# A change to a kernel

A Trainium2 kernel in raw Bass. Each change is traced through the code before it is run; then its result is given, and at the end why.

## The inputs

From the reference program:

~~~python
D_MODEL = 1024
BATCH = 1
SEQ = 1024
DEPTH = 2
QBLOCK = 128
WINDOW = 128
EPS = 1e-6
ROPE_THETA = 10000.0
MLA_HEADS = D_MODEL // 128
MLA_Q_RANK = D_MODEL // 4
MLA_KV_RANK = D_MODEL // 8
MLA_NOPE = 64
MLA_ROPE = 32
MLA_V = 64
SWA_HEADS = D_MODEL // 128
SWA_KV_HEADS = SWA_HEADS // 4
SWA_HEAD_DIM = 64
FOX_HEADS = D_MODEL // 64
FOX_HEAD_DIM = 64
FOX_WIDTH = FOX_HEADS * FOX_HEAD_DIM
FORGET_BIAS_INIT = 2.0
EVEN_WIDTH = MLA_HEADS * MLA_V + SWA_HEADS * SWA_HEAD_DIM
EVEN_SPLITS = (MLA_Q_RANK, MLA_KV_RANK, MLA_ROPE, SWA_HEADS * SWA_HEAD_DIM,
               SWA_KV_HEADS * SWA_HEAD_DIM, SWA_KV_HEADS * SWA_HEAD_DIM, EVEN_WIDTH)
ODD_SPLITS = (FOX_WIDTH, FOX_WIDTH, FOX_WIDTH, FOX_HEADS, FOX_WIDTH)
N_EVEN = (DEPTH + 1) // 2
N_ODD = DEPTH // 2
DEPTH_2 = 1
MIX_WIDTH = D_MODEL
MLSTM_WIDTH = D_MODEL // 2
MLSTM_HEADS = 4
MLSTM_HEAD_DIM = MLSTM_WIDTH // MLSTM_HEADS
CHUNK = 64
CONV_WIDTH = 4
POOL_WIDTH = MIX_WIDTH - MLSTM_WIDTH
MEM_LEN = 256
def setup_inputs(seed=0):
    out = dict(first_inputs(seed))
    for name, value in second_inputs(seed + 1).items():
        if name != "x":
            out[name + "_2"] = value
    return out
def setup_inputs(seed=0):
    import zlib
    import numpy as np
    out = dict(_drawn_inputs(seed))
    spreads = {}
    factors = {'e_g_in': 3.056,
     'e_g_q_a': 8.0,
     'e_g_kv_a': 8.0,
     'e_sinks': 36.514,
     'b_i_2': 64.0,
     'head_norm_g_2': 4.912,
     'router_bias_2': 2.912,
     'ln_moe_b_2': 2.853,
     'o_g_in': 8.0,
     'o_b_f': 5.364,
     'pool_scale_2': 3.677}
    for name, (base, spread) in spreads.items():
        noise = np.random.default_rng([zlib.crc32(name.encode()), seed]).standard_normal(out[name].shape)
        drawn = base * np.exp(spread * noise) if base else spread * noise
        out[name] = __import__('jax').numpy.asarray(drawn.astype(out[name].dtype))
    for name, factor in factors.items():
        out[name] = (out[name] * factor).astype(out[name].dtype)
    return out
~~~

## The kernel

This version passes the check below. Parts that the changes do not touch are left out, as marked.

~~~python
from contextlib import ExitStack
import concourse.bass as bass
from concourse import mybir
F32 = mybir.dt.float32
BF16 = mybir.dt.bfloat16
I32 = mybir.dt.int32
U32 = mybir.dt.uint32
ALU = mybir.AluOpType
ACT = mybir.ActivationFunctionType
AXX = mybir.AxisListType.X
MUL, ADD, SUB, MAX, MIN = ALU.mult, ALU.add, ALU.subtract, ALU.max, ALU.min
S = 1024
D = 1024
NT = 8
# ... lines 15 to 36 left out
C_TI = 896
# ... lines 38 to 42 left out
KW = 256
class Event:
    def __init__(self, sem, base=0):
        self.sem, self.base, self.n = sem, base, 0
    def block(self, n):
        at = self.n
        self.n += n
        return at
    def again(self, n=0):
        at = self.block(n)
        return Event(self.sem, self.base + at)
class Waits:
# ... lines 55 to 60 left out
    def wait_ge(self, event, value):
        if value > self.seen.get(id(event), 0):
            self.eng.wait_ge(event.sem, event.base + value)
            self.seen[id(event)] = value
class Chain:
    def __init__(self, eng, sem):
        self.eng, self.sem, self.n = eng, sem, 0
# ... lines 68 to 72 left out
def program(nc, x, positions, e_g_in, e_w_in, e_g_q_a, e_w_q_up, e_g_kv_a, e_w_kv_up, e_sinks, e_w_out,
# ... lines 74 to 78 left out
    with ctx:
        def event(name):
            return Event(ctx.enter_context(nc.semaphore(name)))
        vec, act, pe, pool, sync = nc.vector, nc.scalar, nc.tensor, nc.gpsimd, nc.sync
        A = ctx.enter_context(nc.sbuf_tensor("arena", [128, 52920], F32))
# ... lines 84 to 87 left out
        PUT = ctx.enter_context(nc.sbuf_tensor("places", [128, 32], I32))
        stacks = ctx.enter_context(nc.sbuf_tensor("stacks", [128, 52], F32))
        STACK, STACK2 = stacks[:, 0:16], stacks[:, 16:52]
        FLG = ctx.enter_context(nc.sbuf_tensor("flag", [128, 1], I32))
        posi = ctx.enter_context(nc.sbuf_tensor("posi", [128, 8], I32))
        x1 = nc.dram_tensor("x1_scratch", (S, D), F32).ap()
        x2 = nc.dram_tensor("x2_scratch", (S, D), F32).ap()
# ... lines 95 to 100 stand in the diff
            a = top[0]
            top[0] += int(words)
            assert top[0] <= 52920, top[0]
            return A[:, a:a + int(words)]
        HT = area(32 * KW).rearrange("p (k s) -> p k s", k=8)
        OT = area(32 * KW).rearrange("p (k s) -> p k s", k=8)
        WR = [area(16 * KW) for _ in range(4)]
        X0 = top[0]
        XB = [area(4 * KW) for _ in range(3)]
        SCR = area(60 * KW)
        CST = area(C_N)
# ... lines 112 to 114 left out
        def scr(kb, words):
            return SCR[:, int(kb * KW):int(kb * KW) + words]
        def bank(b, n=1):
            return PS[:, 512 * b:512 * (b + n)]
        def cols(buf, t):
            return buf[:, :, 128 * t:128 * t + 128]
        def tiled(buf, k):
            return buf.rearrange("p (k c) -> p k c", k=k)
# ... lines 123 to 167 left out
        V = Waits(vec)
        C = Waits(act)
        P = Waits(pe)
        G = Waits(pool)
        Y = Waits(sync)
# ... lines 173 to 176 left out
        xn_done, x_turned = event("tile_normed"), event("tile_turned")
        ht_a, ht_v = event("turned_out_by_act"), event("turned_out_by_dve")
        proj_done, res_done = event("projected"), event("added")
        d_x = [event(f"x_landed_{i}") for i in range(3)]
        d_sx = [event(f"x_stored_{i}") for i in range(3)]
        d_sn = [event(f"normed_stored_{i}") for i in range(2)]
# ... lines 183 to 193 left out
        def load(dst, src, event):
            sync.dma_start(dst, src, allow_slow_non_contiguous=True).then_inc(event.sem, 16)
# ... lines 196 to 217 left out
        for e in (sq_done, eps_done, pow_done, xn_done, ht_a, ht_v):
# ... lines 219 to 223 left out
        def sp_entry():
            wi = e_w_in[0]
            load(XB[0], x[0][0:128, :], d_x[0])
            load(GN, row(e_g_in[0]), d_ge)
# ... lines 228 to 236 left out
            for t in range(3, NT):
                Y.wait_ge(xn_done, t - 2)
# ... lines 239 to 311 left out
        def pe_entry():
            P.wait_ge(d_c, 16)
            for i in range(NT + 2):
                if i == 1:
                    P.wait_ge(const_done, 3)
                if i < NT:
                    P.wait_ge(xn_done, i + 1)
# ... lines 319 to 339 left out
        def act_entry_squares(t):
            C.wait_ge(d_x[t % 3], 16 * (t // 3 + 1))
            C.wait_ge(x_turned, 2 * t - 2)
            act.activation(XN[t % 2], XB[t % 3], ACT.Square, scale=1.0 / 32.0,
                           accum_out=ent[t % 3][:, 0:1]).then_inc(sq_done.sem, 1)
        def act_entry():
            act_entry_squares(0)
            act_entry_squares(1)
            for i in range(NT + 2):
                if i >= 2:
# ... lines 350 to 354 left out
                    act.activation(cn[:, 256:384], lb[:, 256:384], ACT.Square, scale=128.0 ** -0.5,
                                   accum_out=s[:, 1:2]).then_inc(lat_sq.sem, 1)
                if i < NT:
                    C.wait_ge(x_turned, 2 * i + 1)
                    act.activation(HT[:, 0:4, 128 * i:128 * i + 128], tiled(bank(4), 4), ACT.Copy).then_inc(ht_a.sem, 1)
# ... lines 360 to 366 left out
        def dve_entry_norm(t):
            V.wait_ge(pow_done, t + 1)
            vec.scalar_tensor_tensor(XN[t % 2], XB[t % 3], ent[t % 3][:, 2:3], GN, MUL, MUL).then_inc(xn_done.sem, 1)
# ... lines 370 to 461 left out
        def act_queries():
            meet(C, entry_over)
            for i in range(NT + 1):
# ... lines 465 to 467 left out
                if i < NT:
# ... lines 469 to 473 left out
                    act.activation(VM[:, i, :], gb, ACT.Copy, scale=0.5).then_inc(v_out.sem, 1)
                if i >= 1:
                    t = i - 1
                    C.wait_ge(q_turned, 2 * t + 1)
                    act.activation(QT8[0:96, 0:4, 128 * t:128 * t + 128], tiled(bank(4)[0:96, :], 4),
                                   ACT.Copy).then_inc(qt_a.sem, 1)
# ... lines 480 to 510 left out
        class Pairs:
# ... lines 512 to 544 left out
            def turned(self, eng, key):
# ... lines 546 to 596 left out
        def act_pairs(st, exponentials, filler):
            for s in range(st.n + 1):
                if s < st.n:
                    exponentials(s)
                if s >= 1:
                    for dst, src in turned_out(st, C, s - 1, 0):
                        act.activation(dst, src, ACT.Copy).then_inc(pt_a.sem, 1)
                filler(s)
                if s >= 1:
                    for dst, src in turned_out(st, C, s - 1, 1):
                        act.activation(dst, src, ACT.Copy).then_inc(pt_a.sem, 1)
                    if s % 4 == 0 and st.by_act(("o", s // 4 - 1)):
                        st.turned(C, ("o", s // 4 - 1))
                        C.wait_ge(og_done, st.og + s // 4 - 1)
                        act.activation(st.GRT, bank(5), ACT.Copy).then_inc(pt_a.sem, 1)
# ... lines 612 to 643 left out
        def act_gate(src, u, free):
            C.wait_ge(gate_done, free)
            act.activation(GE[u % 2][:, 0:128], src, ACT.Tanh, scale=0.5).then_inc(f_a.sem, 1)
# ... lines 647 to 740 left out
        def act_mla_exponentials(s):
            n, a8 = 128 * (s % 8 + 1), at8[s % 6]
            for h in range(2):
# ... lines 744 to 747 left out
                act.activation(mla.weights(s, h)[:, 0:n], bank(2 * h, 2)[:, 0:n], ACT.Exp, bias=a8[:, h:h + 1],
                               accum_out=a8[:, 2 + h:3 + h]).then_inc(ex_done.sem, 1)
# ... lines 750 to 815 left out
        def act_swa_unit(unit, b):
# ... lines 817 to 824 left out
            elif kind == "v":
                act.activation(VS[:, j, :], bank(b)[:, 0:128], ACT.Copy, scale=0.5).then_inc(f_a.sem, 1)
# ... lines 827 to 902 left out
        def act_swa():
# ... lines 904 to 906 left out
            for s in range(32 + 3):
                if s < 32:
# ... lines 909 to 911 left out
                    for h in range(2):
                        act.activation(sw3[:, h, lo:256], sw3[:, h, lo:256], ACT.Exp, bias=a8[:, h:h + 1],
                                       accum_out=a8[:, 4 + h:5 + h])
# ... lines 915 to 1017 left out
        def act_out_squares(st, i, stored):
# ... lines 1019 to 1022 left out
            act.activation(XN[i % 2], XB[i % 3], ACT.Square, scale=1.0 / 32.0,
                           accum_out=ent[i % 3][:, 0:1]).then_inc(sq_done.sem, 1)
# ... lines 1025 to 1038 left out
        class PairStep:
# ... lines 1040 to 1055 left out
            def rows(self, t, k):
                return OT[:, 4 * k:4 * k + 4, 128 * t:128 * t + 128]
            def bank(self, p, i):
                return bank((7 * (p - self.first) + i) % 4)
# ... lines 1060 to 1092 left out
        def pe_out_pairs(st, names, before, more=None, ahead=None, late={}, begun=0, behind=None, turned=None):
# ... lines 1094 to 1132 left out
        def act_pairs_rms(st, before, stored, made=0, ahead=None):
# ... lines 1134 to 1150 left out
        def act_pairs_ln(st, before, xb, ahead=None, between=None, behind=None):
# ... lines 1152 to 1201 left out
        def dve_pairs_rms(st, names, before, xb, gains, made=0):
# ... lines 1203 to 1241 left out
        def pool_pairs(st, names, before, xb, root_of, last=None):
# ... lines 1243 to 1335 left out
        NLK = tiled(XB[2][:, 0:128], 8)
# ... lines 1337 to 1467 left out
        def pe_fox_unit(unit, ks=range(8)):
# ... lines 1469 to 1476 left out
        def act_fox_unit(unit):
# ... lines 1478 to 1480 left out
            act.activation((QF, KF)[j][0][:, 512 * n:512 * n + 512], fox_bank(unit), ACT.Copy,
                           scale=(0.125, 1.0)[j]).then_inc(ring_a.sem, 1)
# ... lines 1483 to 1688 left out
        def act_fox_scores(u, blocks):
            p, g = u // 2, u % 2
            for b, h in blocks:
                if b < 4 * g:
# ... lines 1693 to 1695 left out
                    act.activation(sx(g, h, b, 0)[:, 0, :], fox_bank(("s", u, b, h)), ACT.Identity,
                                   bias=NLK[:, b, 2 * p + h:2 * p + h + 1]).then_inc(ring_a.sem, 1)
# ... lines 1698 to 1914 left out
            def bank(self, key):
                i = self.of[key][0]
                if self.first is not None:
                    return bank(self.first if i == 0 else 6 + (i - 1) % 2)
                return bank(6 + i % 2)
# ... lines 1920 to 1950 left out
        PSC = stats(4)
# ... lines 1952 to 2065 left out
        def act_mix_tanh(h, w):
            C.wait_ge(conv_done, 2 * h + w + 1)
            C.wait_ge(silu_done, 2 * h + w)
            act.activation(EX, CV[h % 2][w], ACT.Tanh, scale=0.5).then_inc(conv_exp.sem, 1)
        def act_mix_qk(h, w, n):
# ... lines 2071 to 2073 left out
            act.activation(zb[:, 3 + 512 * n:515 + 512 * n], mix.bank(("qk"[w], h, n)), ACT.Copy).then_inc(f_a.sem, 1)
        def act_mix_vo(h, t):
# ... lines 2076 to 2080 left out
            act.activation(VO[h % 2][:, t, 130:258], zb[:, 128:256], ACT.Tanh, scale=0.5).then_inc(f_a.sem, 1)
# ... lines 2082 to 2154 left out
        def act_mix_gates_1():
# ... lines 2156 to 2160 left out
            act.activation(EXg, EXg, ACT.Ln, bias=1.0).then_inc(gate_act.sem, 1)
# ... lines 2162 to 2282 left out
        def act_mix_turned(i):
            h, t = i // 8, i % 8
            C.wait_ge(hn_turned, i + 1)
            act.activation(OT[:, h, 128 * t:128 * t + 128], bank(4)[:, 0:128], ACT.Copy).then_inc(hn_out.sem, 1)
        def act_mixer():
# ... lines 2288 to 2305 left out
            for s in range(32 + 1):
                if s < 32:
                    h, t = s // 8, s % 8
                    C.wait_ge(em_mask, s + 1)
                    act.activation(EM[s % 4], EM[s % 4], ACT.Exp, bias=GC[:, t, h:h + 1]).then_inc(em_exp.sem, 1)
# ... lines 2311 to 2417 left out
        def act_pools(s):
            for piece in POOLS.get(s, ()):
                if piece[0] == "u":
# ... lines 2421 to 2426 left out
                    act.activation(UP[1 - g % 2][:, 512 * n:512 * n + 512], mix.bank(piece), ACT.Copy).then_inc(f_a.sem, 1)
                else:
                    g = piece[1]
                    C.wait_ge(z_done, 24)
                    for n in range(2):
                        mix.made(C, ("pm", g, n))
                        act.activation(OT[:, 4 + g, 512 * n:512 * n + 512], mix.bank(("pm", g, n)), ACT.Identity,
                                       scale=PSC[:, g:g + 1]).then_inc(f_a.sem, 1)
# ... lines 2435 to 2455 left out
        lnst = [stats(18) for _ in range(3)]
# ... lines 2457 to 2464 left out
        def sp_out_ln(st, src, *dst, late=None):
            for t in range(NT):
                if t == NT - 1 and late is not None:
                    late()
                Y.wait_ge(xn_done, st.xn + t + 1)
                for d in dst:
                    sync.dma_start(d[128 * t:128 * t + 128, :], XN[t % 2]).then_inc(d_sn[t % 2].sem, 16)
                if t + 3 < NT:
                    load_tile(src, t + 3, st)
        def dve_layer_norm(st, t, gains, stored, per):
# ... lines 2475 to 2477 left out
            if t >= 2:
                V.wait_ge(d_sn[t % 2], stored[t % 2] + per * (t // 2))
# ... lines 2480 to 2482 left out
            if t == NT - 1:
                vec.scalar_tensor_tensor(xn[:, 0:512], xn[:, 0:512], s[:, 15:16], BN_L[:, 0:512], MUL,
                                         ADD).then_inc(xn_half.sem, 1)
                vec.scalar_tensor_tensor(xn[:, 512:1024], xn[:, 512:1024], s[:, 15:16], BN_L[:, 512:1024], MUL,
                                         ADD).then_inc(xn_done.sem, 1)
            else:
                vec.scalar_tensor_tensor(xn, xn, s[:, 15:16], BN_L, MUL, ADD).then_inc(xn_done.sem, 1)
        def dve_pairs_ln(st, names, before, gains, stored, per=16):
            meet(V, before)
            for name in names:
                landed(V, name)
            dve_pair_right(st)
            for p in range(4):
                dve_pair(st, p, 1)
                dve_pair(st, p, 2)
                if p:
                    dve_turned(st, 2 * p - 2)
                dve_pair(st, p, 3)
                if p:
                    dve_turned(st, 2 * p - 1)
                dve_pair(st, p, 4)
                V.wait_ge(res_done, st.res + 2 * p + 1)
                dve_layer_stats(lnst[2 * p % 3], XB[2 * p % 3])
                dve_layer_norm(st, 2 * p, gains, stored, per)
                dve_pair(st, p, 5)
                dve_pair(st, p, 6)
                V.wait_ge(res_done, st.res + 2 * p + 2)
                dve_layer_stats(lnst[(2 * p + 1) % 3], XB[(2 * p + 1) % 3])
                dve_layer_norm(st, 2 * p + 1, gains, stored, per)
            dve_turned(st, 7)
# ... lines 2513 to 2555 left out
        cross_over = over(ox_a, ox_v, px_a, px_v, xo_done, xv_done, px_turned)
# ... lines 2557 to 2590 left out
        def act_cross_quad(n):
            C.wait_ge(qx_made, 7 * n + 1)
            act.activation(cross_places(n)[0], bank(7 * n % 4), ACT.Copy, scale=1.0 / 16.0).then_inc(qx_first.sem, 1)
# ... lines 2594 to 2661 left out
        def pe_cross():
# ... lines 2663 to 2679 left out
            for s in range(NT + 2):
# ... lines 2681 to 2688 left out
                for c in CROSS_VALUES.get(s, ())[:2]:
# ... lines 2690 to 2696 left out
                for c in CROSS_VALUES.get(s, ())[2:]:
# ... lines 2698 to 2710 left out
        def act_cross_values(g, c):
            if c % 2 == 0:
                C.wait_ge(xv_done, 8 * g + c + 1)
                act.activation(OT[:, c, 512 * g:512 * g + 512], bank(6), ACT.Copy).then_inc(ox_a.sem, 1)
# ... lines 2715 to 2718 left out
        def act_cross_memory():
            for t in range(2):
                for half in range(2):
                    C.wait_ge(mem_turned, 2 * t + half + 1)
                    act.activation(MT[:, 4 * half:4 * half + 4, 128 * t:128 * t + 128], tiled(bank(4 + half), 4),
                                   ACT.Copy).then_inc(mem_a.sem, 1)
        def act_cross_keys(j, c):
            xu.made(C, ("k", j, c))
            act.activation(KX[:, 4 * j + c, :], xu.bank(("k", j, c))[:, 0:256], ACT.Copy).then_inc(f_a.sem, 1)
# ... lines 2728 to 2731 left out
        def act_cross():
# ... lines 2733 to 2739 left out
            for s in range(NT + 2):
                for c in CROSS_VALUES.get(s, ())[:2]:
                    act_cross_values(*c)
                if 1 <= s <= NT:
                    t = s - 1
                    C.wait_ge(px_turned, 2 * t + 1)
                    act.activation(HT[:, 0:4, 128 * t:128 * t + 128], tiled(bank(4), 4), ACT.Copy).then_inc(px_a.sem, 1)
                if s < NT:
# ... lines 2748 to 2750 left out
                    for h in range(4):
                        m = act.activation(PX[s % 2][:, 256 * h:256 * h + 256], sc[:, 256 * h:256 * h + 256], ACT.Exp,
                                           bias=e[:, h:h + 1], accum_out=e[:, 4 + h:5 + h])
                    m.then_inc(xe_done.sem, 1)
                for c in CROSS_VALUES.get(s, ())[2:]:
                    act_cross_values(*c)
        def dve_cross():
# ... lines 2758 to 2766 left out
            for s in range(NT + 2):
# ... lines 2768 to 2771 left out
                for c in CROSS_VALUES.get(s, ())[:2]:
# ... lines 2773 to 2784 left out
                        m = vec.tensor_scalar(w, w, e[:, 8 + h:9 + h], None, MUL)
                    m.then_inc(xo_done.sem, 1)
                for c in CROSS_VALUES.get(s, ())[2:]:
                    dve_cross_values(*c)
        out4 = PairStep(False, w_o4, [scr(24, 2048), scr(32, 2048), scr(2, 2048)],
# ... lines 2790 to 2796 stand in the diff
        RS = [OT[:, n, 0:512] for n in range(2)]
        RBs = scr(0.5, 16)
        IO = scr(0.5625, 128)
        d_r = d_aug[3].again()
        WD = [scr(24, 2048), scr(32, 2048)]
        d_d = [d.again() for d in d_aug[0:2]]
# ... lines 2803 to 2806 left out
        def load_down(e):
            load_k(tiled(WD[e % 2], 2), w_down_2[0][ORDER[e]], d_d[e % 2])
        def sp_out4():
# ... lines 2810 to 2812 left out
            meet(Y, cross_over)
            for d, n in x3_stored:
                Y.wait_ge(d, n)
            load(GN_L, row(ln_x_g_2[0]), d_g)
            load(BN_L, row(ln_x_b_2[0]), d_g)
            for t in range(3):
                load_tile(x3, t, out4)
            load(WF[:, :, 0:16], router_w_2.rearrange("(k p) c -> p k c", p=128), d_r)
            load(RBs, row(router_bias_2), d_r)
            load(IO, cst[:, C_N:C_N + 128], d_r)
            def first_down():
# ... lines 2824 to 2830 stand in the diff
            P.wait_ge(d_r, 48)
            if t == 3:
                pe_shares(4, bank(7), WF, 0)
            elif t == 5:
                pe_route_sum(0, range(4))
            elif t == 6:
# ... lines 2837 to 2839 left out
            elif t == 7:
# ... lines 2841 to 2849 left out
        def act_route_most():
            act_shares(5, RS[1], bank(7), 0, 384)
            C.wait_ge(r_done, 7)
            act.activation(SCO[:, 0:112], bank(6)[:, 0:112], ACT.Exp, scale=-1.0).then_inc(r_exp.sem, 1)
# ... lines 2854 to 2867 left out
        GSL, WHO = rt(32), rt(32)
# ... lines 2869 to 2879 left out
        def act_route():
            act_shares(6, RS[1], bank(4), 384, 512)
            C.wait_ge(r_done, NT)
            act.activation(SCO[:, 112:128], bank(5)[:, 112:128], ACT.Exp, scale=-1.0).then_inc(r_exp.sem, 1)
            C.wait_ge(r_lo, 1)
            act.activation(tiled(WHERE, 16)[:, :, 32:64], tiled(BLK, 16), ACT.Identity,
                           scale=CST[:, C_TI:C_TI + 1]).then_inc(r_lo.sem, 1)
# ... lines 2887 to 2904 left out
        def dve_route():
# ... lines 2906 to 2911 left out
            for i_ in range(2):
                vs(vec.tensor_scalar(HIC[:, 8 * i_:8 * i_ + 8], CST[:, C_TI:C_TI + 8], CST[:, C_TI:C_TI + 1], -float(S),
# ... lines 2914 to 3006 left out
            vec.tensor_scalar(IDX[:, :], WHO, float(S), None, ADD).then_inc(r_index.sem, 1)
            vs(vec.scalar_tensor_tensor(GSL, WHO, 0.0, KIND, ALU.is_ge, MUL))
            vs.done()
            vec.scalar_tensor_tensor(PUT[:, :], WHO, float(S), GSL, ADD, ADD).then_inc(r_index.sem, 1)
# ... lines 3011 to 3033 left out
        def dve_slot_gates():
# ... lines 3035 to 3046 left out
            vec.tensor_reduce(GSL, bank(6)[:, 0:96].rearrange("p (i c) -> p c i", c=32), AXX, ADD).then_inc(gs_done.sem, 1)
# ... lines 3048 to 3051 left out
        OTf = [OT[:, k, :] for k in range(8)]
        XG = OTf[0:4]
        XT = [tiled(A[:, 12288 + 2048 * i:12288 + 2048 * i + 8 * NS], 8) for i in range(2)]
        d_xg = [event(f"rows_landed_{i}") for i in range(4)]
        d_put = event("rows_added_to_tokens")
        xg_turned, xt_a, xt_v = event("rows_turned"), event("rows_out_by_act"), event("rows_out_by_dve")
        gu_half, gu_done, ge_exp, ht_done = event("gate_projected"), event("up_projected"), event("gate_tanh"), event("hidden")
        dn_done, ys_a, ys_v = event("down_projected"), event("down_out_by_act"), event("down_out_by_dve")
# ... lines 3060 to 3063 left out
        def column(i):
            e = ORDER[2 * (i // 3)]
            return (2 * e, 2 * (e + 4), 2 * e + 1)[i % 3]
        def gather(j):
            c = block_of(j)
            G.wait_ge(xg_turned, 2 * (j - 3))
            pool.indirect_dma_start(out=XG[j % 4], out_offset=None, in_=x4,
# ... lines 3071 to 3136 stand in the diff
            G.wait_ge(eps_done, n_eps + u + 1)
# ... lines 3138 to 3148 stand in the diff
        def pool_unit_put(u):
            c = unit_column(u)
# ... lines 3151 to 3167 stand in the diff
            for d, n in x4_stored:
                G.wait_ge(d, n)
            meet(G, out4_over)
            G.wait_ge(r_index, 1)
# ... lines 3172 to 3234 stand in the diff
                P.wait_ge(xt_a, j)
                P.wait_ge(xt_v, j)
            turn_tile(XG[j % 4], xg_turned, turned_bank(j), turned_bank(j) + 1)
        def turned_bank(j):
            return 2 if j == 1 else 4
        def pe_moe_down(x):
# ... lines 3241 to 3244 left out
            P.wait_ge(ys_v, i - 1)
# ... lines 3246 to 3251 left out
            m.then_inc(dn_done.sem, 1)
            if x % 2:
                i += 1
                P.wait_ge(ys_a, min(i - 1, 21))
                P.wait_ge(ys_v, i - 1)
# ... lines 3257 to 3262 left out
                m.then_inc(dn_done.sem, 1)
        def pe_moe():
# ... lines 3265 to 3269 left out
            for x in range(17):
                y = x // 2
                if x < 16:
# ... lines 3273 to 3282 left out
                    m.then_inc(gu_done.sem, 1)
# ... lines 3284 to 3290 left out
        def moe_turned(eng, copy, j, k0, src, done):
            y = j // 3
            if j % 3 == 1:
                eng.wait_ge(gu_done, 2 * y)
                for side in range(2):
                    m = copy(XT[side][:, k0:k0 + 4, 128:192], tiled(src, 4)[:, :, 64 * side:64 * side + 64])
            else:
                x = 2 * y + j % 3 // 2
                eng.wait_ge(gu_done, x - 1)
                m = copy(XT[x % 2][:, k0:k0 + 4, 0:128], tiled(src, 4))
            m.then_inc(done.sem, 1)
        def act_moe_turned(j):
            C.wait_ge(xg_turned, 2 * j + 1)
            moe_turned(C, lambda dst, src: act.activation(dst, src, ACT.Copy), j, 0, bank(turned_bank(j)), xt_a)
# ... lines 3305 to 3310 left out
        def act_moe():
# ... lines 3312 to 3315 left out
            for x in range(17):
                if x < 16:
                    C.wait_ge(gu_half, x + 1)
                    C.wait_ge(ht_done, x - 1)
                    act.activation(GEX[x % 2], bank(0)[:, 0:2 * NS], ACT.Tanh, scale=0.5).then_inc(ge_exp.sem, 1)
                for u in units_at(x, "gated"):
# ... lines 3322 to 3324 left out
                for u in units_at(x, "turned"):
                    act_unit(u)
                for i in moe_downs(x):
                    if i < 21:
                        c = column(i)
                        C.wait_ge(dn_done, i + 1)
                        C.wait_ge(gs_done, 1)
                        C.wait_ge(d_put, 48 * ((i - 3) // 3 + 1))
                        act.activation(YS[i % 3][:, 0:512], bank((2, 6)[i % 2]), ACT.Identity,
# ... lines 3334 to 3340 stand in the diff
            moe_turned(V, vec.tensor_copy, j, 4, bank(turned_bank(j) + 1), xt_v)
        def dve_moe():
            meet(V, out4_over)
            for j in range(2):
                dve_moe_turned(j)
            dve_slot_gates()
            for x in range(17):
                if x < 16:
# ... lines 3349 to 3352 left out
                    for u in units_at(x, "gated"):
                        dve_unit(u)
                    V.wait_ge(gu_done, x + 1)
                    V.wait_ge(dn_done, 3 * ((x - 3) // 2 + 1))
# ... lines 3357 to 3359 left out
                for u in units_at(x, "turned"):
                    dve_unit(u)
                for i in moe_downs(x):
                    if i < 21:
                        c = column(i)
                        V.wait_ge(dn_done, i + 1)
                        V.wait_ge(d_put, 48 * ((i - 3) // 3 + 1))
                        vec.tensor_scalar(YS[i % 3][:, 512:1024], bank((3, 7)[i % 2]), GSL[:, c:c + 1], None, MUL).then_inc(ys_v.sem, 1)
# ... lines 3368 to 3383 stand in the diff
        fb_z, fb_h, fb_t, fb_tc, fb_y, fb_add, fb_x = (
            e.again() for e in (proj_done, ht_done, xg_turned, xt_a, dn_done, res_done, ge_exp))
        fb_mean, fb_sq, fb_eps, fb_pow, fb_xn = (e.again() for e in (mean_known, last_sq, eps_done, pow_done, xn_done))
        fb_end, fb_st, fb_step, fb_x4 = event("all_summed"), event("all_stored"), event("all_step"), event("all_tokens_landed")
        vf = Chain(vec, fb_step.sem)
        gw3 = v3(GWt, 16)
# ... lines 3390 to 3396 stand in the diff
            Y.wait_ge(gu_done, 16)
            Y.wait_ge(dn_done, 24)
            load(OT, x4.rearrange("(t p) c -> p t c", p=128), fb_x4)
            for e in range(16):
# ... lines 3401 to 3408 left out
        def pe_all():
            for e in range(16):
                wb, wd = tiled(WR[e % 2], 8), tiled(WD[e % 2], 2)
                P.wait_ge(fb_w[e % 2], 48 * (e // 2 + 1))
                for t in range(NT):
                    i = 8 * e + t
                    P.wait_ge(fb_h, i - 1)
                    if i == 0:
                        P.wait_ge(ys_a, 21)
                        P.wait_ge(ys_v, 24)
# ... lines 3419 to 3434 left out
        def act_all():
            for i in range(128):
                C.wait_ge(fb_z, i + 1)
                C.wait_ge(fb_t, i - 1)
                act.activation(HS[i % 2][:, 256:512], bank(6 + i % 2)[:, 0:256], ACT.Exp, scale=-1.0).then_inc(fb_x.sem, 1)
                C.wait_ge(fb_t, i + 1)
                C.wait_ge(fb_y, i - 1)
                act.activation(HF[i % 2], bank(4 + i % 2)[:, 0:256], ACT.Copy).then_inc(fb_tc.sem, 1)
            C.wait_ge(fb_add, 128)
            for t in range(NT):
                C.wait_ge(fb_xn, t)
                C.wait_ge(fb_sq, t)
                act.activation(XB[2], OTf[t], ACT.Copy, scale=-1.0 / D, accum_out=lnst[0][:, 1:2]).then_inc(fb_mean.sem, 1)
                C.wait_ge(fb_mean, t + 1)
                act.activation(XB[2], OTf[t], ACT.Square, bias=lnst[0][:, 1:2], accum_out=lnst[0][:, 2:3]).then_inc(fb_sq.sem, 1)
        def pool_all():
            for t in range(NT):
                G.wait_ge(fb_eps, t + 1)
                root(lnst[0][:, 4:5], lnst[0][:, 3:4]).then_inc(fb_pow.sem, 1)
        def dve_all():
# ... lines 3455 to 3470 left out
            for t in range(NT):
                a, o = lnst[0], HT[:, t, :]
                V.wait_ge(fb_mean, t + 1)
                vf(vec.scalar_tensor_tensor(o, OTf[t], a[:, 1:2], XB[0], ADD, MUL))
                V.wait_ge(fb_sq, t + 1)
                vec.tensor_scalar(a[:, 3:4], a[:, 2:3], 1.0 / D, LN_EPS / ALPHA ** 2, MUL, ADD).then_inc(fb_eps.sem, 1)
                V.wait_ge(fb_pow, t + 1)
                vf.done()
                vec.scalar_tensor_tensor(o, o, a[:, 4:5], XB[1], MUL, ADD).then_inc(fb_xn.sem, 1)
            V.wait_ge(fb_xn, NT)
            vec.memset(GSL, 0.0).then_inc(fb_end.sem, 1)
        def all_end(eng):
            eng.wait_ge(fb_end, 1)
# ... lines 3484 to 3490 stand in the diff
            sp_fox_first()
            sp_out1()
            sp_fox()
            sp_out2()
# ... lines 3495 to 3499 left out
        def pe_program():
# ... lines 3501 to 3504 left out
            pe_out_pairs(out1, ("out 1a", "out 1b"), swa_nearly_over, ahead=pe_fox_ahead, behind=pe_fox_behind, begun=1,
                         late={(1, 0): lambda: meet(P, swa_over)})
            pe_fox()
            pe_out_pairs(out2, out2_names, fox_nearly_over, ahead=pe_mixer_ahead, behind=pe_mixer_behind,
                         late={(1, 3): lambda: P.wait_ge(res_done, out2.res + 2), (2, 0): lambda: P.wait_ge(st_out, 16)})
            pe_mixer()
            pe_out_pairs(out3, ("out 3a", "out 3b"), mix_used, ahead=pe_cross_ahead,
                         late={(0, 1): pe_mix_last_30, (0, 3): pe_mix_last_31, (3, 0): lambda: P.wait_ge(hn_out, 32),
                               (3, 5): lambda: pe_cross_memory(0), (3, 6): lambda: pe_cross_memory(1)},
                         turned=lambda: P.wait_ge(mem_a, 4))
            pe_cross()
            pe_out_pairs(out4, ("out 4a", "out 4b"), cross_over, pe_route)
            pe_route_slots()
            pe_moe()
        def act_program():
# ... lines 3520 to 3529 left out
            act_pairs_ln(out4, cross_over, x_out4, act_route_most, act_route_ahead)
            act_route()
            act_moe()
        def dve_program():
# ... lines 3534 to 3536 left out
            dve_swa()
            dve_pairs_rms(out1, ("out 1a", "out 1b"), swa_over, x_out1, g_out1 + 16)
            dve_fox()
            dve_pairs_rms(out2, out2_names, fox_over, x_out2, g_out2 + 16, 1)
# ... lines 3541 to 3547 stand in the diff
            pool_entry()
            pool_pairs(out1, ("out 1a", "out 1b"), swa_nearly_over, x_out1, pool_rms_root, lambda: meet(G, swa_over))
            pool_fox()
            pool_rms_root(out2, 0)
# ... lines 3552 to 3556 left out
            pool_pairs(out4, ("out 4a", "out 4b"), cross_over, x_out4, pool_ln_root)
# ... lines 3558 to 3603 left out
def kernel(**inputs):
# ... lines 3605 to 3610 left out
    for name in _INS:
        a = _np.ascontiguousarray(inputs[name])
        arrays[f"in_{name}_dram"] = a
        args.append(nc.dram_tensor(f"in_{name}_dram", a.shape, _mybir.dt.from_np(a.dtype), kind="ExternalInput").ap())
    a = constants()
    arrays["in_tables_dram"] = a
    args.append(nc.dram_tensor("in_tables_dram", a.shape, _mybir.dt.from_np(a.dtype), kind="ExternalInput").ap())
    args.append(nc.dram_tensor("out_0_dram", (1, S, D), F32, kind="ExternalOutput").ap())
# ... lines 3619 to 3621 left out
~~~

## The check

Each version is built for the chip and then run in the instruction-level simulator with its race detector on. The run must end, and the outputs must be finite and agree with the reference within bounds. A version can fail by a data race, a semaphore race, a deadlock, NaN or inf, wrong values, a read of memory that it has not written, or a refusal by the build. The simulator fills memory that was never written with NaN and refuses most reads of bytes that still belong to an earlier tile.

## Change 1, to the kernel above

~~~diff
--- before.py
+++ after.py
@@ -95,6 +95,7 @@
         x3 = nc.dram_tensor("x3_scratch", (S, D), F32).ap()
         x4 = nc.dram_tensor("x4_scratch", (S, D), F32).ap()
         x5 = nc.dram_tensor("x5_scratch", (S, D), F32).ap()
+        x6 = nc.dram_tensor("x6_scratch", (S, D), F32).ap()
         decay_rows = nc.dram_tensor("decay_scratch", (4, S), F32).ap()
         top = [0]
         def area(words):
@@ -2790,7 +2791,7 @@
                         [[scr(10 + 6 * i + 2 * j, 512) for j in range(3)] for i in range(2)], [scr(22, 512), scr(40, 512), scr(42, 512)])
         g_out4 = d_g.block(32)
         x_out4 = x_block()
-        s_out4 = [d.block(32 * 4) for d in d_sn]
+        s_out4 = [d.block(48 * 4) for d in d_sn]
         x4_stored = over(*d_sn)
         r_done = event("routed")
         out4_over = over(res_done, xn_done, ht_a, ht_v, x_turned, r_done) + out4.over
@@ -2824,7 +2825,7 @@
                 Y.wait_ge(out4.made, 28)
                 load_down(0)
                 load_down(1)
-            sp_out_ln(out4, x3, x4, x5, late=first_down)
+            sp_out_ln(out4, x3, x4, x5, x6, late=first_down)
             load_expert(2)
             load_expert(3)
         def pe_route(t):
@@ -3071,66 +3072,73 @@
                                     in_offset=bass.IndirectOffsetOnAxis(ap=IDX[:, c:c + 1].bitcast(U32), axis=0),
                                     bounds_check=S - 1, oob_is_err=False
                                     ).then_inc(d_xg[j % 4].sem, 16)
-        UNITS = NT + 6
+        UNITS = NT + 9
         mean_known, last_sq, last_gain = event("mean_known"), event("last_squares"), event("last_gained")
         n_eps, n_pow, n_xn = eps_done.block(UNITS), pow_done.block(UNITS), xn_done.block(UNITS)
         mean_known.block(UNITS)
         last_sq.block(UNITS)
-        d_in = [d.again() for d in (*d_x, *d_sn)] + [event(f"sum_landed_{t}") for t in range(5, NT)]
-        d_out = event("output_stored")
+        d_in = [d.again() for d in (*d_x, d_sn[0])]
+        d_out, d_written = d_sn[1].again(), event("rows_written")
         for d_ in d_xg:
             d_.block(96)
-        d_base = [d.again() for d in d_xg] + [event(f"last_rows_landed_{i}") for i in range(2)]
+        landed_b = [event(f"last_rows_landed_{i}") for i in range(5)]
+        d_base = landed_b[0:3] + [d.again() for d in d_xg] + landed_b[3:5]
         FREE = [[WR[turns[i]][:, 1024 * k:1024 * k + 1024] for k in range(4)] for i in range(3)]
+        hole = A[:, 12288:16384].rearrange("p (a b) -> p a b", a=2)[:, :, 1536:2048]
         def unit(u):
-            if u < NT:
-                return FREE[0][u] if u < 4 else scr(56, 1024) if u == 4 else FREE[1][u - 5]
-            return FREE[2][u - NT] if u < NT + 3 else OTf[u - NT - 3]
+            if u < 4:
+                return hole if u % 2 else tiled(scr(56, 1024), 2)
+            place = FREE[0][u - 4] if u < NT else FREE[1 + (u - NT) // 3][(u - NT) % 3] if u < NT + 6 else OTf[u - NT - 6]
+            return tiled(place, 2)
+        def rows(u):
+            return unit(u).rearrange("p a b -> p (a b)")
         def unit_column(u):
-            return column(u - NT + 18)
+            return column(u - NT + 15)
         def units_at(x, place):
-            return {(13, "turned"): (0, 1), (14, "gated"): (3,), (14, "turned"): (4,), (15, "gated"): (7,)}.get((x, place), ())
+            return {(10, "gated"): (0,), (10, "turned"): (1,), (12, "gated"): (2,), (12, "turned"): (3,), (13, "gated"): (4,),
+                    (13, "turned"): (5,), (14, "gated"): (7,), (14, "turned"): (8,)}.get((x, place), ())
         def units_behind(i):
-            return {18: (2,), 19: (5,), 20: (6,)}.get(i, ())
+            return {18: (6,), 19: (9,), 20: (10,)}.get(i, ())
         def load_unit(t):
-            load(unit(t), x5[128 * t:128 * t + 128, :], d_in[t])
+            load(unit(t), tiled(x5[128 * t:128 * t + 128, :], 2), d_in[t % 4])
         def store_unit(t):
             Y.wait_ge(xn_done, n_xn + t + 1)
-            sync.dma_start(out[0][128 * t:128 * t + 128, :], unit(t)).then_inc(d_out.sem, 16)
+            sync.dma_start(tiled(out[0][128 * t:128 * t + 128, :], 2), unit(t)).then_inc(d_out.sem, 16)
         def act_unit(u):
             a = lnst[u % 3]
             if u < NT:
-                C.wait_ge(d_in[u], 16)
-            elif u < NT + 3:
+                C.wait_ge(d_in[u % 4], 16 * (u // 4 + 1))
+            elif u < NT + 6:
                 C.wait_ge(d_base[u - NT], 16)
             else:
-                C.wait_ge(ys_v, u - NT + 19)
+                C.wait_ge(ys_v, u - NT + 16)
             C.wait_ge(xn_done, n_xn + u - 2)
             C.wait_ge(last_sq, u)
-            act.activation(XB[2], unit(u), ACT.Copy, scale=-1.0 / D, accum_out=a[:, 1:2]).then_inc(mean_known.sem, 1)
+            act.activation(tiled(XB[2], 2), unit(u), ACT.Copy, scale=-1.0 / D, accum_out=a[:, 1:2]).then_inc(mean_known.sem, 1)
             C.wait_ge(mean_known, u + 1)
-            act.activation(XB[2], unit(u), ACT.Square, bias=a[:, 1:2], accum_out=a[:, 2:3]).then_inc(last_sq.sem, 1)
+            act.activation(tiled(XB[2], 2), unit(u), ACT.Square, bias=a[:, 1:2], accum_out=a[:, 2:3]).then_inc(last_sq.sem, 1)
         def dve_unit_gain(u):
             a = lnst[u % 3]
             V.wait_ge(d_g, g_moe + 32)
             V.wait_ge(last_sq, u + 1)
             vec.tensor_scalar(a[:, 3:4], a[:, 2:3], 1.0 / D, LN_EPS / ALPHA ** 2, MUL, ADD).then_inc(eps_done.sem, 1)
-            vec.scalar_tensor_tensor(unit(u), unit(u), a[:, 1:2], XB[0], ADD, MUL).then_inc(last_gain.sem, 1)
+            vec.scalar_tensor_tensor(unit(u), unit(u), a[:, 1:2], tiled(XB[0], 2), ADD, MUL).then_inc(last_gain.sem, 1)
         def dve_unit_out(u):
             V.wait_ge(pow_done, n_pow + u + 1)
             V.wait_ge(last_gain, u + 1)
-            vec.scalar_tensor_tensor(unit(u), unit(u), lnst[u % 3][:, 4:5], XB[1], MUL, ADD).then_inc(xn_done.sem, 1)
+            vec.scalar_tensor_tensor(unit(u), unit(u), lnst[u % 3][:, 4:5], tiled(XB[1], 2), MUL, ADD).then_inc(xn_done.sem, 1)
         def dve_unit(u):
             dve_unit_gain(u)
-            if u:
+            if u >= NT and u not in (NT, NT + 3):
                 dve_unit_out(u - 1)
+            if u < NT or u == NT + 2:
+                dve_unit_out(u)
         def dve_rows_added(i):
-            c, z = column(i), unit(i - 21 + NT + 3)
+            c, z = column(i), unit(i - 15 + NT)
             V.wait_ge(dn_done, i + 1)
-            V.wait_ge(d_base[i - 18], 16)
+            V.wait_ge(d_base[i - 15], 16)
             for h in range(2):
-                m = vec.scalar_tensor_tensor(z[:, 512 * h:512 * h + 512], bank((2, 6)[i % 2] + h), GSL[:, c:c + 1],
-                                             z[:, 512 * h:512 * h + 512], MUL, ADD)
+                m = vec.scalar_tensor_tensor(z[:, h], bank((2, 6)[i % 2] + h), GSL[:, c:c + 1], z[:, h], MUL, ADD)
             m.then_inc(ys_v.sem, 1)
         def pool_unit_root(u):
             a = lnst[u % 3]
@@ -3138,11 +3146,11 @@
             root(a[:, 4:5], a[:, 3:4]).then_inc(pow_done.sem, 1)
         def pool_unit_rows(u):
             c = unit_column(u)
-            if u < NT + 3:
-                G.wait_ge(gu_done, 15)
+            if u < NT + 6:
+                G.wait_ge(gu_done, 14 + (u - NT) // 3)
             else:
                 G.wait_ge(xg_turned, 48)
-            pool.indirect_dma_start(out=unit(u), out_offset=None, in_=x5[0:S, :],
+            pool.indirect_dma_start(out=rows(u), out_offset=None, in_=x6,
                                     in_offset=bass.IndirectOffsetOnAxis(ap=IDX[:, c:c + 1].bitcast(U32), axis=0),
                                     bounds_check=S - 1, oob_is_err=False
                                     ).then_inc(d_base[u - NT].sem, 16)
@@ -3151,17 +3159,17 @@
             if u < NT + 3:
                 G.wait_ge(d_out, 128)
             else:
-                G.wait_ge(d_put, 384)
+                G.wait_ge(d_written, 48 * ((u - NT) // 3))
             G.wait_ge(xn_done, n_xn + u + 1)
             pool.indirect_dma_start(out=out[0], out_offset=bass.IndirectOffsetOnAxis(
-                ap=PUT[:, c:c + 1].bitcast(U32), axis=0), in_=unit(u), in_offset=None,
-                bounds_check=S - 1, oob_is_err=False).then_inc(d_put.sem, 16)
+                ap=PUT[:, c:c + 1].bitcast(U32), axis=0), in_=rows(u), in_offset=None,
+                bounds_check=S - 1, oob_is_err=False).then_inc(d_written.sem, 16)
         def pool_put(i):
             c = column(i)
             G.wait_ge(ys_a, i + 1)
             G.wait_ge(ys_v, i + 1)
             G.wait_ge(d_put, 48 * (i // 3))
-            pool.indirect_dma_start(out=x5, out_offset=bass.IndirectOffsetOnAxis(
+            pool.indirect_dma_start(out=x5 if i < 12 else x6, out_offset=bass.IndirectOffsetOnAxis(
                 ap=PUT[:, c:c + 1].bitcast(U32), axis=0), in_=YS[i % 3], in_offset=None,
                 bounds_check=S - 1, oob_is_err=False, compute_op=ADD).then_inc(d_put.sem, 16)
         def pool_moe():
@@ -3172,63 +3180,98 @@
             for j in range(4):
                 gather(j)
             G.wait_ge(r_index, 2)
-            for y in range(7):
+            def gathers(y):
                 for j in range(3 * y + 4, min(3 * y + 7, 24)):
                     gather(j)
-                if y < 6:
-                    for i in range(3 * y, 3 * y + 3):
-                        pool_put(i)
+            for y in range(4):
+                gathers(y)
+                for i in range(3 * y, 3 * y + 3):
+                    pool_put(i)
+            gathers(4)
+            pool_put(12)
             pool_unit_root(0)
             pool_unit_root(1)
-            for d in d_in:
+            pool_put(13)
+            pool_put(14)
+            gathers(5)
+            pool_put(15)
+            pool_unit_root(2)
+            pool_unit_root(3)
+            pool_put(16)
+            pool_put(17)
+            gathers(6)
+            pool_unit_root(4)
+            G.wait_ge(d_put, 288)
+            for u in (8, 9, 10):
+                pool_unit_rows(u)
+            pool_unit_root(5)
+            for d in d_base[0:3]:
                 G.wait_ge(d, 16)
             pool_put(18)
-            for u in (2, 3, 4):
+            for u in (6, 7, 8):
                 pool_unit_root(u)
             pool_put(19)
-            pool_unit_root(5)
+            pool_unit_root(9)
             pool_put(20)
-            pool_unit_root(6)
+            pool_unit_root(10)
+            for u in (8, 9, 10):
+                pool_unit_put(u)
             G.wait_ge(d_put, 336)
-            for u in (8, 11, 9, 12, 10, 13):
+            for u in (11, 14, 12, 15, 13, 16):
                 pool_unit_rows(u)
-            pool_unit_root(7)
-            pool_unit_root(8)
-            pool_unit_root(9)
-            pool_unit_put(8)
-            pool_unit_root(10)
-            pool_unit_put(9)
-            pool_unit_put(10)
             pool_unit_root(11)
             pool_unit_root(12)
             pool_unit_put(11)
             pool_unit_root(13)
             pool_unit_put(12)
             pool_unit_put(13)
+            pool_unit_root(14)
+            pool_unit_root(15)
+            pool_unit_put(14)
+            pool_unit_root(16)
+            pool_unit_put(15)
+            pool_unit_put(16)
         def sp_moe():
             meet(Y, out4_over)
             for d, n in x4_stored:
                 Y.wait_ge(d, n)
             load(XB[0], row(ln_moe_g_2[0]), d_g)
             load(XB[1], row(ln_moe_b_2[0]), d_g)
-            for x in range(1, 13):
+            def expert_ahead(x):
                 Y.wait_ge(gu_done, x)
                 load_expert(x + 3)
+            def down_ahead(x):
                 Y.wait_ge(dn_done, 3 * ((x - 1) // 2 + 1))
                 load_down(x + 1)
-            Y.wait_ge(d_put, 288)
-            for t in range(5):
+            for x in range(1, 9):
+                expert_ahead(x)
+                down_ahead(x)
+            expert_ahead(9)
+            Y.wait_ge(d_put, 192)
+            load_unit(0)
+            load_unit(1)
+            store_unit(0)
+            store_unit(1)
+            down_ahead(9)
+            down_ahead(10)
+            Y.wait_ge(d_out, 32)
+            load_unit(2)
+            load_unit(3)
+            expert_ahead(10)
+            expert_ahead(11)
+            store_unit(2)
+            Y.wait_ge(gu_done, 13)
+            for t in range(4, 7):
                 load_unit(t)
-            Y.wait_ge(gu_done, 14)
-            for t in range(5, NT):
-                load_unit(t)
-            for t in range(3):
+            store_unit(3)
+            load_unit(7)
+            down_ahead(11)
+            expert_ahead(12)
+            down_ahead(12)
+            for t in range(4, NT):
                 store_unit(t)
-            Y.wait_ge(dn_done, 21)
-            load_down(14)
-            load_down(15)
-            for t in range(3, NT):
-                store_unit(t)
+            down_ahead(13)
+            down_ahead(14)
         def pe_moe_turn(j):
             P.wait_ge(d_xg[j % 4], 16 * (j // 4 + 1))
             if j != 1:
@@ -3334,7 +3377,7 @@
                                        scale=GSL[:, c:c + 1]).then_inc(ys_a.sem, 1)
                     for u in units_behind(i):
                         act_unit(u)
-            for u in range(NT, UNITS):
+            for u in range(NT + 3, UNITS):
                 act_unit(u)
         def dve_moe_turned(j):
             V.wait_ge(xg_turned, 2 * j + 2)
@@ -3368,16 +3411,16 @@
                     for u in units_behind(i):
                         dve_unit(u)
                 if x == 15:
-                    dve_unit(8)
+                    dve_unit(11)
                     dve_rows_added(21)
-                    dve_unit(9)
-                    dve_unit(10)
+                    dve_unit(12)
+                    dve_unit(13)
             dve_rows_added(22)
             dve_rows_added(23)
-            dve_unit(11)
-            dve_unit(12)
-            dve_unit(13)
-            dve_unit_out(13)
+            dve_unit(14)
+            dve_unit(15)
+            dve_unit(16)
+            dve_unit_out(16)
         fb_w = [d.again() for d in d_w[0:2]]
         for d_, n_ in ((xg_turned, 48), (xt_a, 24), (ht_done, 16), (dn_done, 24), (ge_exp, 16)):
             d_.block(n_)
@@ -3390,7 +3433,7 @@
         HS = [scr(40 + 2 * i, 512) for i in range(2)]
         HF = [scr(44 + 2 * i, 256) for i in range(2)]
         def sp_all():
-            Y.wait_ge(d_put, 432)
+            Y.wait_ge(d_written, 144)
             Y.wait_ge(d_out, 128)
             Y.wait_ge(xn_done, n_xn + UNITS)
             Y.wait_ge(xg_turned, 48)
@@ -3484,7 +3527,7 @@
             eng.wait_ge(fb_st, 16 * NT)
         def sp_last():
             Y.wait_ge(d_out, 128)
-            Y.wait_ge(d_put, 432)
+            Y.wait_ge(d_written, 144)
         def sp_program():
             sp_entry()
             sp_window()
@@ -3541,7 +3584,7 @@
             dve_mixer()
             dve_pairs_ln(out3, ("out 3a", "out 3b"), mix_read, g_out3 + 32, s_out3)
             dve_cross()
-            dve_pairs_ln(out4, ("out 4a", "out 4b"), cross_over, g_out4 + 32, s_out4, 32)
+            dve_pairs_ln(out4, ("out 4a", "out 4b"), cross_over, g_out4 + 32, s_out4, 48)
             dve_route()
             dve_moe()
         def pool_program():
~~~

### Trace

1. Hunks in order.
 - New DRAM scratch `x6`.
 - `s_out4` goes from 32*4 to 48*4 per `d_sn`; `sp_out_ln` stores to x4, x5 and x6.
 - `UNITS` goes from 14 to 17. `d_in` is now d_x and d_sn[0], `d_out` is d_sn[1].again(), and `d_written` is new; `d_base` has 9 events.
 - `unit` gains `hole` and a tiled view. `units_at`, `units_behind`, `load_unit`, `store_unit`, `act_unit`, `dve_unit` and `dve_rows_added` are renumbered.
 - Pool gathers rows from x6, and its puts split at i<12. The row writes count on `d_written`.
 - `pool_moe` and `sp_moe` are reordered. The act and dve tails, `sp_all`, `sp_last` and the per=48 argument follow.

2. Counts on `d_sn`. Each tile makes three stores of 16, so 48 per tile and 192 per semaphore for four tiles. `V.wait_ge(d_sn[t % 2], stored[t % 2] + per * (t // 2))` with per=48 needs 48, 96 and 144, which are full sums. `x4_stored` is taken after the block. Both `sp_moe` and `pool_moe` wait for it, so x6 is completely written before any put or gather of it. This closes.

3. Reused load semaphores. Can `load_unit(4)` on d_in[0] fill the wait for unit 0?
 - It is issued after `store_unit(2)`, which waits xn_done n_xn+3. Unit 0 is then finished.
 - Loads 5 and 6 follow the same wait, and units 1 and 2 are finished.
 - Load 7 follows `store_unit(3)`, so unit 3 is finished.
 - `act_unit` waits 16*(u//4+1): 16 for 0..3 and 32 for 4..7.
 - `d_out`: only stores 0 and 1 are issued when `Y.wait_ge(d_out, 32)` runs, so 32 means both completed. 128 is all eight.
 - The DMA rule of the Trainium skill (only the full count proves landing) is met.

4. `hole`. HT takes words 0..8191 and OT 8192..16383. XT[0] is 12288..13823 and XT[1] 14336..15871, since 8*192 = 1536. The hole is 13824..14335 and 15872..16383, clear of both and of XG (8192..12287). Units 1 and 3 use it; units 0 and 2 use scr(56), four KB up to the end of SCR. Reloading with units 2 and 3 follows d_out 32. The placements of `rt` temporaries, YS and GEX are left out. Earlier, scr(56) was already a unit during the MoE, though later.

5. WR slots. `load_expert(x + 3)` waits gu_done x, so expert 12's slot frees at 13, expert 13's at 14 and expert 14's at 15. Units 4..7 (FREE[0]) wait gu_done 13. Rows 8..10 (FREE[1]) wait 14+0 and rows 11..13 (FREE[2]) wait 14+1 = 15. Rows 14..16 (OTf[0..2]) wait xg_turned 48. These match the old thresholds of 14 and 15 for the same slots. `turns` itself is left out.

6. `d_base`. Units 8..10 use fresh events, units 11..14 use d_xg[0..3] and units 15 and 16 use fresh ones. Could unit 11's increment meet a PE wait for j=20? gu_done 15 means x=14 is projected, so j=20, 21 and 22 were consumed; d_xg[0..2] are safe. d_xg[3] (j=23) is reused by unit 14 only after xg_turned 48. `dve_rows_added(21)` uses unit 14 and d_base[6], and `act_unit(14)` waits ys_v 22. Consistent.

7. Values: do x6 rows lack the adds that went to x5?
 - `column` pairs experts e and e+4, so e lies in 0..3 or 8..11.
 - The three puts of one y are issued with no `d_put` wait between them and accumulate, and one mixed block holds both experts' rows. The Trainium skill says that duplicate or concurrent accumulates lose additions. The base therefore needs e and e+4 to share no token, which is routing inside one group of four.
 - Then y<4 (experts 0..7) and y>=4 (8..15) share no token, if `ORDER` takes the low half first. `ORDER` and the router are left out.
 - x5 is then final for the low half after i<12, and x6 holds the high half.

8. Coverage: y=4 has no unit of its own. With two experts per token inside a group, a y=4 token has its other expert in y=5, 6 or 7. Units 8..10 write y=5 rows after d_put 288. Units 11..13 (y=6) and 14..16 (y=7) read x6 after 336, and y=7 adds its own part in SBUF. Output overwrites are ordered by d_written 48 and 96, so the latest sum wins. The expert count per token is not printed.

9. DRAM ordering. Loads of x5 follow d_put 192; put 12 itself waits 192 and goes to x6. Gathers 8..10 follow 288, and their landing is awaited before `pool_put(18)`. Gathers 11..16 follow 336, with no later put. `pool_unit_put(8)` waits d_out 128 before writing over the stored tiles. No unordered pair is found.

10. Deadlock. The old unit order 0,1 | 2 | 3,4 | 5,6 | 7 places i=18 in moe_downs(13) and i=19, 20 in moe_downs(14). So i=12 is at 9, i=13, 14 at 10, i=15 at 11 and i=16, 17 at 12.
 - Unit 0 (10 gated) needs root 0, after gathers(4) and put 12. ys of i=12 comes before it. Closed.
 - Root 1 precedes puts 13, 14, and unit 1 (10 turned) precedes downs(10).
 - Roots 2 and 3 follow put 15; units 2 and 3 are at 12, before i=16. Root 4 follows put 17 and gathers(6), and unit 4 is at 13 gated.
 - Root 5 is at 13 turned, before put 18; unit 6 follows i=18. Roots 7 and 8 precede put 19, unit 9 follows i=19 and unit 10 follows i=20. All agree.

11. Sync queue.
 - Expert 12 is loaded before the d_put 192 wait, and that wait needs i=11 only.
 - store_unit(0) and (1) need iteration 10, for which experts up to 12 and downs up to 9 are issued.
 - down_ahead(9) and (10) wait dn 15, produced in downs(10), and load WD 10 and 11 for iterations 11 and 12.
 - store_unit(2) needs iteration 12; experts 13 and 14 are already issued.
 - store_unit(3) needs 12 turned. Then WD 12 (dn 18), expert 15 and WD 13 follow.
 - Stores 4..7 need at most 14 gated, before WD 14 and 15 are needed. No cycle.

12. `dve_unit` order. Units 0..7 go out at once. Gain 8; gain 9, out 8; gain 10, out 9, out 10. Gain 11 has no out. Then 12..16 each put out the previous, and a final out(16) follows: 17 increments in order. `act_unit(u)` waits xn u-2, protecting lnst[u%3]; last_sq u protects XB[2].

13. Totals: nine row writes give d_written 144, used in `sp_all` and `sp_last`. Semaphores: six `event()` calls removed (three sums, one output, two last rows), six added.

14. Operands. unit, XB views and `z[:, h]` are [128,2,512] and [128,512], with dim 0 as partitions; both SBUF inputs start at partition 0. `rows(u)` merges only contiguous units, u>=8. Rows skipped by bounds hold old finite weights or rows, and their writes are skipped too.

15. Weighing. No certain fault appears. The riskiest accesses are the x6 gathers for units 8..10, closed by `G.wait_ge(d_put, 288)` and the d_base waits, and `hole`, closed by XT's 1536-word extent. What remains is the unprinted `ORDER`, the routing width and temporaries possibly lying in the hole. The forecast is a pass.

Verdict before the run: it passes the check (chance of passing: 80 in 100).

### Result

The version passed the check. It also gave the right result on a Trainium2 chip.

## Why change 1 passed

A near version failed with a semaphore race:

~~~text
SemaphoreRace: PE (I-7885) waits for semaphore $227 rows_landed_2 >= 96, which can be met by Pool (I-17180) (incremented it to 96) and also by Pool (I-17197) (incremented it to 112): on hardware the wait may pass after either.
~~~

From that version to this one:

~~~diff
--- before.py
+++ after.py
@@ -3082,5 +3082,6 @@
         for d_ in d_xg:
             d_.block(96)
-        d_base = [d.again() for d in d_xg] + [event(f"last_rows_landed_{i}") for i in range(5)]
+        landed_b = [event(f"last_rows_landed_{i}") for i in range(5)]
+        d_base = landed_b[0:3] + [d.again() for d in d_xg] + landed_b[3:5]
         FREE = [[WR[turns[i]][:, 1024 * k:1024 * k + 1024] for k in range(4)] for i in range(3)]
         hole = A[:, 12288:16384].rearrange("p (a b) -> p a b", a=2)[:, :, 1536:2048]
@@ -3129,8 +3130,8 @@
         def dve_unit(u):
             dve_unit_gain(u)
+            if u >= NT and u not in (NT, NT + 3):
+                dve_unit_out(u - 1)
             if u < NT or u == NT + 2:
                 dve_unit_out(u)
-            elif u not in (NT, NT + 3):
-                dve_unit_out(u - 1)
         def dve_rows_added(i):
             c, z = column(i), unit(i - 15 + NT)
~~~

The fragile place is the second use of `d_xg` as landing semaphores for the gathered rows. Block j's gather counts on `d_xg[j % 4]`, so blocks 2, 6, 10, 14, 18 and 22 bring `rows_landed_2` to 96, the value PE awaits before turning block 22.

In the near version `d_base` began with `d_xg`, so unit 10 used `d_xg[2]`. After `G.wait_ge(d_put, 288)`, its gather waits only for `G.wait_ge(gu_done, 14 + (u - NT) // 3)`, which is 14. That covers experts up to x=13, hence blocks up to 20, but neither the landing of block 22's rows nor its turn. Unit 10's increment to 112 could therefore also meet PE's wait for 96. The message names exactly these values; it gives no unit, but unit 10's gather is the only increment of `d_xg[2]` after block 22's.

`d_base = landed_b[0:3] + [d.again() for d in d_xg] + landed_b[3:5]` gives units 8 to 10 fresh events. Units 11 to 13 take `d_xg[0..2]` after gu_done 15, which needs blocks 21 and 22; unit 14 takes `d_xg[3]` after `xg_turned` 48. The kernel before the change used `d_xg` for units 8 to 11 safely, behind gu_done 15 and `xg_turned` 48.

The near version's `elif` also skipped `dve_unit_out(9)`, leaving `xn_done` one short; the message does not show that. The deciding rule, one wait met by two increments, comes from the message.

The trace in hindsight. The forecast was right. Step 6 decided it: "j=20, 21 and 22 were consumed" at gu_done 15, with `d_xg[3]` held back to `xg_turned` 48. Step 12 closed the other repaired place with 17 ordered increments (8 + 3 + 6). Steps 7 and 8 rested on the unprinted `ORDER` and routing width, steps 10 and 11 on `moe_downs`, step 4 on unprinted temporaries, step 5 on `turns`. The pass settles those doubts for the tested inputs, and the chip run gave the right result too. Step 15 ranked the x6 gathers and `hole` as riskiest and left out the semaphore reuse that the near version broke.

To carry over. When gathers reusing old landing semaphores are moved earlier, check for each reused semaphore that the gather's own wait proves the last old waiter has passed, or that the increments it counts have all arrived. Recheck this per index, because a threshold lowered from 15 to 14 can uncover only some of them.
